# A change to a kernel

A Trainium2 kernel in Tile. Each change is traced through the code before it is run; then its result is given, and at the end why.

## The inputs

From the reference program:

~~~python
D_MODEL = 1024
BATCH = 1
SEQ = 256
DEPTH = 2
GRID_W = 64
CTX_LEN = 256
N_EVEN = (DEPTH + 1) // 2
N_ODD = DEPTH // 2
N_MOD = 9
NORM_EPS = 1e-6
MACARON = 0.5
FFN_HIDDEN = 256 * ((8 * D_MODEL // 3 + 255) // 256)
DA_HEADS = D_MODEL // 128
DA_HEAD_DIM = 64
DA_WIDTH = DA_HEADS * 2 * DA_HEAD_DIM
DA_SUBLN_EPS = 1e-5
Q_BLOCK = 128
ROPE_BASE = 10000.0
SSD_HEAD_DIM = 64
SSD_INNER = D_MODEL
SSD_HEADS = SSD_INNER // SSD_HEAD_DIM
SSD_GROUPS = 2
SSD_STATE = 128
SSD_CONV = 5
SSD_CHUNK = 128
SSD_CONV_DIM = SSD_INNER + 2 * SSD_GROUPS * SSD_STATE
SSD_NORM_EPS = 1e-5
SSD_DT_MIN = 0.001
SSD_DT_MAX = 0.1
EVEN_IN = 3 * DA_WIDTH + SSD_INNER + SSD_CONV_DIM + 2 * SSD_HEADS
EVEN_OUT = DA_WIDTH + SSD_INNER
TM_HEAD = 64
TM_HEADS = D_MODEL // TM_HEAD
TM_DECAY_LORA = 64
TM_AAA_LORA = 64
TM_MV_LORA = 32
TM_GATE_LORA = 160
TM_GN_EPS = 64e-5
kernel_name = 'hybrid_diffattn_ssd_rwkv7_macaron_dit'
_first_inputs = setup_inputs
_narrow_inputs = setup_inputs
~~~

The reference program's inputs, by name, type and shape:

~~~text
x: float32 [1, 256, 1024]
c: float32 [1, 1024]
ctx: float32 [1, 256, 1024]
c_ctx: float32 [1024]
ada_w: float32 [2, 1024, 9216]
ada_b: float32 [2, 9216]
norm_w: float32 [2, 6, 1024]
ffn_w_in: float32 [2, 2, 1024, 5632]
ffn_w_out: float32 [2, 2, 2816, 1024]
ev_w_in: float32 [1, 1024, 5664]
ev_w_out: float32 [1, 2048, 1024]
da_lambda: float32 [1, 4, 64]
da_subln: float32 [1, 128]
ssd_conv_w: float32 [1, 5, 1536]
ssd_conv_b: float32 [1, 1536]
ssd_dt_bias: float32 [1, 2, 16]
ssd_a_log: float32 [1, 2, 16]
ssd_d: float32 [1, 16]
ssd_norm: float32 [1, 1024]
tm_mu: float32 [1, 6, 1024]
tm_w_r: float32 [1, 1024, 1024]
tm_w_k: float32 [1, 1024, 1024]
tm_w_v: float32 [1, 1024, 1024]
tm_w_o: float32 [1, 1024, 1024]
tm_w0: float32 [1, 2, 1024]
tm_w1: float32 [1, 2, 1024, 64]
tm_w2: float32 [1, 2, 64, 1024]
tm_a0: float32 [1, 2, 1024]
tm_a1: float32 [1, 2, 1024, 64]
tm_a2: float32 [1, 2, 64, 1024]
tm_g1: float32 [1, 1024, 160]
tm_g2: float32 [1, 160, 1024]
tm_k_k: float32 [1, 1024]
tm_k_a: float32 [1, 1024]
tm_r_k: float32 [1, 1024]
tm_ln_w: float32 [1, 1024]
tm_ln_b: float32 [1, 1024]
tm_v0: float32 [0, 1024]
tm_v1: float32 [0, 1024, 32]
tm_v2: float32 [0, 32, 1024]
~~~

## The kernel

This version passes the check below. Parts that the changes do not touch are left out, as marked.

~~~python
from contextlib import ExitStack
import math
import numpy as np
import concourse.bass as bass
import concourse.tile as tile
from concourse import mybir
F32 = mybir.dt.float32
F32R = mybir.dt.float32r
AF = mybir.ActivationFunctionType
ALU = mybir.AluOpType
AX = mybir.AxisListType
PSUM = bass.MemoryType.PSUM
D = 1024
T = 512
NF = 2816
NMOD = 9
class Weights:
# ... lines 18 to 37 left out
    def _split(self):
# ... lines 39 to 51 left out
        parts = [K.nc.scalar.copy(out=hi, in_=raw),
# ... lines 53 to 77 left out
class Kern:
# ... lines 79 to 120 left out
    def setup(self):
# ... lines 122 to 141 left out
        for l in range(2):
# ... lines 143 to 147 left out
            c = self.const.tile([128, 120], F32, name=f"cols{l}")
# ... lines 149 to 165 left out
    def ada_chunk(self, l, m, k):
# ... lines 167 to 173 left out
        if k == 7:
            r = self.small.tile([128, 256], F32, tag="adar", name="adar", bufs=2)
            self.nc.scalar.copy(out=r, in_=self.ada_ps)
# ... lines 177 to 188 left out
    def ada_mod(self, l, m, r):
# ... lines 190 to 192 left out
        b = self.bc[l][:, m, :].rearrange("p (j h) -> p j h", h=2).unsqueeze(3).to_broadcast([128, 4, 2, 2])
# ... lines 194 to 198 left out
        elif kind == 1:
            w = self.nwc[l][:, 2 * s, :].unsqueeze(2).to_broadcast([128, 8, 2])
            nc.vector.scalar_tensor_tensor(out=o, in0=o, scalar=1.0, in1=w, op0=ALU.add, op1=ALU.mult)
            self.g[l, s] = o
        else:
            w = self.nwc[l][:, 2 * s + 1, :].unsqueeze(2).to_broadcast([128, 8, 2])
# ... lines 205 to 211 left out
    def ada_gate(self, l, s, streams=(0, 1)):
# ... lines 213 to 215 left out
        for r in streams:
            for h in range(2):
                ps = self.bank((4, 128))
                for k in range(4):
                    nc.tensor.transpose(ps[:, k, :], o[:, 4 * h + k, r:r + 1].to_broadcast([128, 128]), self.ident)
                nc.scalar.copy(out=t[:, r, 512 * h:512 * h + 512], in_=ps.rearrange("p a b -> p (a b)"))
# ... lines 222 to 232 left out
    def start(self):
        nc = self.nc
        def norm(tt):
            x, junk = self.ya[:, tt, :], self.tmp.tile([128, D], F32, tag="xn", name="xn")
            nc.scalar.dma_start(out=x, in_=self.x_src(tt))
            nc.scalar.activation(out=x, in_=x, func=AF.Copy, scale=self.rstd(x, junk))
# ... lines 239 to 242 left out
        def products(j):
            vs = []
            for m in range(2):
# ... lines 246 to 254 left out
                nc.scalar.copy(out=v, in_=ps[0:64, :])
                vs.append(v)
            return vs
        def modulate(j, vs):
            ks = slice(2 * j, 2 * j + 2)
            pt = self.bank((2, 64))
            for m, (o, v) in enumerate(zip((sh, g), vs)):
                nc.tensor.transpose(pt[:, m, :], v, self.ident[0:64, 0:64])
                nc.vector.tensor_tensor(out=o[:, ks], in0=pt[:, m].rearrange("p (i q) -> p i q", q=32)[:, :, 0:2],
                                        in1=self.bc[0][:, m, ks].unsqueeze(2).to_broadcast([128, 2, 2]), op=ALU.add)
            nc.vector.scalar_tensor_tensor(out=g[:, ks], in0=g[:, ks], scalar=1.0, in1=self.nwc[0][:, 0, ks].unsqueeze(2).to_broadcast([128, 2, 2]),
                                           op0=ALU.add, op1=ALU.mult)
            hf = self.tmp.tile([128, 4, 128], F32, tag="hf", name="hf", bufs=2).rearrange("p a b -> p (a b)").rearrange("p (a b) -> p a b", a=2)
            for i in range(2):
                k = 2 * j + i
                x = xt[k // 4][:, k % 4]
                if i:
                    nc.scalar.activation(out=hf[:, i], in_=x, func=AF.Identity, scale=g[:, k, 1:2], bias=sh[:, k, 1:2])
                else:
                    nc.vector.tensor_scalar(out=hf[:, i], in0=x, scalar1=g[:, k, 1:2], scalar2=sh[:, k, 1:2], op0=ALU.mult, op1=ALU.add)
            nc.scalar.copy(out=self.hth[:, ks, 0:256], in_=hf)
# ... lines 276 to 286 left out
        for j in range(4):
# ... lines 288 to 291 left out
            if j == 0:
                for tt in range(2):
                    for h in range(2):
# ... lines 295 to 297 left out
                        nc.scalar.copy(out=xt[h][:, :, tt * 128:tt * 128 + 128], in_=ps)
# ... lines 299 to 315 left out
    def pre(self, tt, l, s, x, out=None):
        xn = self.tmp.tile([128, D], F32, tag="xn", name="xn", bufs=self.xn_bufs)
        rs = self.rstd(x, xn)
        self.nc.scalar.activation(out=xn, in_=x, func=AF.Copy, scale=rs)
        return lambda: self.modulate(tt, l, s, xn, out)
    def modulate(self, tt, l, s, xn, out=None, own=2):
# ... lines 322 to 324 left out
        for h in range(2):
# ... lines 326 to 330 left out
            for k in range(4):
# ... lines 332 to 335 left out
                else:
                    nc.scalar.activation(out=hf[:, k, :], in_=ps[:, k, :], func=AF.Identity, scale=g[:, kk, r:r + 1],
                                         bias=sh[:, kk, r:r + 1])
            if out is None:
                nc.scalar.copy(out=self.hth[:, ks, c], in_=hf)
# ... lines 341 to 410 left out
    def ffn_in(self, l, s, m, c0, n, gh, gl):
        nc = self.nc
        sg, early = [], self.early if m == 0 else None
        for u in range(2):
# ... lines 415 to 421 left out
            for q in range(2):
# ... lines 423 to 428 left out
                else:
# ... lines 430 to 433 left out
                    nc.scalar.copy(out=hi, in_=t)
# ... lines 435 to 437 left out
    def ffn(self, l, s, tts, epi):
# ... lines 439 to 441 left out
        for p, (m0, nk) in enumerate(self.PARTS):
# ... lines 443 to 447 left out
            if p < 2:
                for hf in range(2):
# ... lines 450 to 457 left out
                    for t in range(len(tts)):
                        ya = self.ya[:, t, hf * 512:hf * 512 + 512]
                        if p == 0:
                            nc.scalar.copy(out=ya, in_=acc[t])
# ... lines 462 to 498 left out
def rope_tables():
    rows = 256 // 64
    row = np.repeat(np.arange(rows, dtype=np.float32), 64)
    col = np.tile(np.arange(64, dtype=np.float32), rows)
    inv = (np.float32(HPI) ** (-np.arange(16, dtype=np.float32) / np.float32(16))).astype(np.float32)
    c, s = np.zeros((128, 256), np.float32), np.zeros((128, 256), np.float32)
    for p in range(128):
        d = p % 64
        ang = ((row if d < 32 else col) * inv[d % 16]).astype(np.float32)
# ... lines 508 to 564 left out
def mixer0(K, c, epi, dbg=None):
# ... lines 566 to 568 left out
    with K.ctx_stack() as ctx:
# ... lines 570 to 573 left out
        with side("right", "ssd", 1) as sp, side("right", "ssdc", 2) as vp:
            S = SSD(K, c, sp, vp, scr_pool, xfm)
# ... lines 576 to 589 left out
                vproj(K, vtm, 1)
                for m in (0, 2):
                    proj_fm(K, "z", m, Z.evac)
        if dbg:
            dbg("y", xfm)
        op = ctx.enter_context(side("right", "m0o", 1))
        ofm = [op.tile([128, T], F32, name=f"ofm{h}") for h in range(8)]
        with side("right", "att", 2) as ap:
            Z.sum[1] = op.tile([128, T], F32, name="zsum1")
            rq, rg = attention(K, c, op, ap, vtm, ofm, Z)
        late.close()
        if dbg:
            dbg("att", ofm)
            dbg("yz", xfm)
        K.old = lambda j: mp.tile([128, 2, T], F32R, tag=f"xfm{j}", name="old")
        out0(K, c, op, xfm, ofm, rq, rg, epi)
def consts0(K, ctx):
    mp = ctx.enter_context(K.tc.tile_pool(name="m0k", bufs=1, side="left"))
    def fill():
        with K.tc.tile_pool(name="m0t", bufs=1, side="left", reuse_waits="tile") as cp:
            return consts0_(K, mp, cp)
    return fill
def consts0_(K, mp, cp):
    nc, ins = K.nc, K.ins
    c = {}
    for d, op_mult in enumerate((-1, 1)):
        t = mp.tile([128, 128], F32, name=f"tri{d}")
        nc.gpsimd.affine_select(out=t, in_=K.ones, pattern=[[-op_mult, 128]], compare_op=ALU.is_ge, fill=0.0,
                                base=0, channel_multiplier=op_mult)
        c["tri", d] = t
    rows = cp.tile([96, 128], F32, name="rows0")
    nc.sync.dma_start(out=rows[0:60, :], in_=ins["ssd_conv_w"][0].rearrange("k (m p) -> (k m) p", p=128))
    nc.sync.dma_start(out=rows[60:72, :], in_=ins["ssd_conv_b"][0].rearrange("(m p) -> m p", p=128))
    nc.sync.dma_start(out=rows[72:80, :], in_=ins["ssd_norm"][0].rearrange("(m p) -> m p", p=128))
    nc.sync.dma_start(out=rows[80:81, :], in_=ins["da_subln"])
    ps = K.bank((81,))
    nc.tensor.transpose(ps, rows[0:81, :], K.ident[0:81, 0:81])
    cols = mp.tile([128, 81], F32, name="cols0")
    nc.vector.tensor_copy(cols, ps)
    nc.vector.tensor_scalar(out=cols[:, 0:72], in0=cols[:, 0:72], scalar1=0.5, scalar2=None, op0=ALU.mult)
    c["cw"] = cols[:, 0:60].rearrange("p (k m) -> p k m", k=5)
    c["cb"] = cols[:, 60:72]
    c["nw"] = cols[:, 72:80]
    lam_init = 0.8 - 0.6 * math.exp(-0.3 * 0)
    sub = mp.tile([128, 1], F32, name="subln")
    nc.vector.tensor_scalar(out=sub, in0=cols[:, 80:81], scalar1=1.0 - lam_init, scalar2=None, op0=ALU.mult)
    c["sub"] = sub
    db = cp.tile([128, 16], F32, name="dskip")
    nc.sync.dma_start(out=db, in_=ins["ssd_d"][0].partition_broadcast(128))
    dc = mp.tile([128, 8], F32, name="dcol")
    for h in range(2):
        nc.vector.tensor_copy(dc[64 * h:64 * h + 64, :], db[64 * h:64 * h + 64, :].rearrange("p (q h) -> p h q", h=2)[:, h, :])
    c["d"] = dc
    dtc = mp.tile([128, 2], F32, name="dtc")
    with nc.allow_non_contiguous_dma(reason="32 values"):
        nc.sync.dma_start(out=dtc[96:128, 0:1], in_=ins["ssd_dt_bias"][0].rearrange("d (h o) -> (d h) o", o=1))
        nc.sync.dma_start(out=dtc[96:128, 1:2], in_=ins["ssd_a_log"][0].rearrange("d (h o) -> (d h) o", o=1))
    ac = mp.tile([128, 2], F32, name="acol")
    nc.scalar.activation(out=ac[96:128, 0:1], in_=dtc[96:128, 1:2], func=AF.Exp)
    nc.vector.tensor_scalar(out=ac[96:128, 1:2], in0=ac[96:128, 0:1], scalar1=-1.0, scalar2=None, op0=ALU.mult)
    c["dtb"], c["a"] = dtc[96:128, 0:1], ac[96:128, 1:2]
    lb = cp.tile([128, 4, 64], F32, name="lamb")
    nc.sync.dma_start(out=lb, in_=ins["da_lambda"][0].partition_broadcast(128))
    lp = cp.tile([128, 2, 64], F32, name="lamp")
    lv = lb.rearrange("p (a b) d -> p a b d", b=2)
    nc.vector.tensor_tensor(out=lp, in0=lv[:, :, 0, :], in1=lv[:, :, 1, :], op=ALU.mult)
    ls = cp.tile([128, 4], F32, name="lams")
    nc.vector.tensor_reduce(out=ls[:, 0:2], in_=lp, axis=AX.X, op=ALU.add)
    nc.scalar.activation(out=ls[:, 2:4], in_=ls[:, 0:2], func=AF.Exp)
    lam = mp.tile([128, 2], F32, name="lam")
    nc.gpsimd.memset(lam[:, 0:1], 1.0)
    nc.vector.tensor_tensor(out=ls[:, 0:1], in0=ls[:, 3:4], in1=ls[:, 2:3], op=ALU.subtract)
    nc.vector.tensor_scalar(out=lam[:, 1:2], in0=ls[:, 0:1], scalar1=-lam_init, scalar2=None, op0=ALU.add)
    c["lam"] = lam
    return c
class SSD:
    def __init__(self, K, c, sp, vp, scr_pool, xfm):
        self.K, self.c, self.sp, self.vp, self.xfm = K, c, sp, vp, xfm
        self.scr = scr_pool.tile([32, T], F32, name="acscr")
        self.bfm = [sp.tile([128, T], F32, name=f"bfm{g}") for g in range(2)]
        self.cfm = [sp.tile([128, T], F32, name=f"cfm{g}") for g in range(2)]
        self.btm = sp.tile([128, 2, 4, 128], F32, name="btm")
        self.xtm = [sp.tile([128, 4, 512], F32, name=f"xtm{g}") for g in range(2)]
        self.dtm, self.acs, self.toend, self.cdec = (sp.tile([128, 4, 32], F32, name=n) for n in ("dtm", "acs", "toend", "cdec"))
    def steps(self, tp):
        K, nc, c = self.K, self.K.nc, self.c
        dtm, acs, toend, cdec = self.dtm, self.acs, self.toend, self.cdec
        (wh, wl) = K.W.get(("dt",))
        ps = K.bank()
        for k in range(8):
            K.mm3(ps, wh[:, k, :], wl[:, k, :], K.hth[:, k, :], K.htl[:, k, :], k == 0, k == 7)
        s = slice(96, 128)
        u = tp.tile([128, 4, T], F32, name="dtw")
        nc.scalar.activation(out=u[s, 0, :], in_=ps[s, :], func=AF.Identity, bias=c["dtb"])
        nc.scalar.activation(out=u[s, 1, :], in_=u[s, 0, :], func=AF.Abs)
        nc.scalar.activation(out=u[s, 1, :], in_=u[s, 1, :], func=AF.Exp, scale=-1.0)
        nc.scalar.activation(out=u[s, 1, :], in_=u[s, 1, :], func=AF.Ln, bias=1.0)
        nc.vector.scalar_tensor_tensor(out=u[s, 2, :], in0=u[s, 0, :], scalar=0.0, in1=u[s, 1, :], op0=ALU.max, op1=ALU.add)
        nc.vector.tensor_scalar(out=u[s, 3, :], in0=u[s, 2, :], scalar1=c["a"], scalar2=None, op0=ALU.mult)
        pt = K.bank((4, 2, 32))
        for t in range(4):
            for w in range(2):
                nc.tensor.transpose(pt[:, t, w, :], u[s, 2 + w, t * 128:t * 128 + 128], K.ident[s, s])
        dta = tp.tile([128, 4, 32], F32, name="dta")
        nc.vector.tensor_copy(dtm, pt[:, :, 0, :])
        nc.vector.tensor_copy(dta, pt[:, :, 1, :])
        rows = tp.tile([32, 2, T], F32, name="acsr")
        for t in range(4):
            pr = K.bank((2, 128))
            for d in range(2):
                nc.tensor.matmul(pr[0:32, d, :], lhsT=dta[:, t, :], rhs=c["tri", d], start=True, stop=True)
            nc.vector.tensor_scalar(out=rows[:, :, t * 128:t * 128 + 128], in0=pr[0:32], scalar1=-1.0, scalar2=None, op0=ALU.mult)
        for d in range(2):
            nc.gpsimd.dma_start(out=self.scr[d * 16:d * 16 + 16, :], in_=rows[d * 16:d * 16 + 16, d, :])
        pa = [K.bank((4, 16)) for _ in range(2)]
        for d in range(2):
            nc.tensor.matmul(pa[d], lhsT=c["tri", d], rhs=dta[:, :, d * 16:d * 16 + 16], start=True, stop=True)
        ptot = K.bank((4, 32))
        nc.tensor.matmul(ptot, lhsT=K.ones, rhs=dta, start=True, stop=True)
        for d in range(2):
            nc.vector.tensor_scalar(out=acs[:, :, d * 16:d * 16 + 16], in0=pa[d], scalar1=-1.0, scalar2=None, op0=ALU.mult)
        nc.vector.tensor_tensor(out=toend, in0=ptot, in1=acs, op=ALU.add)
        nc.scalar.activation(out=toend, in_=toend, func=AF.Exp)
        nc.vector.tensor_tensor(out=toend, in0=toend, in1=dtm, op=ALU.mult)
        nc.scalar.activation(out=cdec, in_=ptot, func=AF.Exp)
    def conv(self, m, ps):
        K, nc, c = self.K, self.K.nc, self.c
        pv = ps.rearrange("p (a b) -> p a b", a=2)
        cv = self.vp.tile([128, 2, 256], F32, tag="cv", name="cv")
        nc.scalar.activation(out=cv, in_=pv, func=AF.Identity, scale=c["cw"][:, 2, m:m + 1], bias=c["cb"][:, m:m + 1])
        for k in (0, 1, 3, 4):
            o = slice(max(0, 2 - k), min(256, 258 - k))
            i = slice(max(0, k - 2), min(256, 254 + k))
            nc.vector.scalar_tensor_tensor(out=cv[:, :, o], in0=pv[:, :, i], scalar=c["cw"][:, k, m:m + 1], in1=cv[:, :, o],
                                           op0=ALU.mult, op1=ALU.add)
        dst = self.xfm[m] if m < 8 else (self.bfm[m - 8] if m < 10 else self.cfm[m - 10])
        th = self.vp.tile([128, T], F32, tag="th", name="th", bufs=1)
        cv = cv.rearrange("p a b -> p (a b)")
        nc.scalar.activation(out=th, in_=cv, func=AF.Tanh)
        nc.vector.scalar_tensor_tensor(out=dst, in0=th, scalar=1.0, in1=cv, op0=ALU.add, op1=ALU.mult)
        if m >= 10:
            return
        tm = self.xtm[m // 4][:, :, (m % 4) * 128:(m % 4) * 128 + 128] if m < 8 else self.btm[:, m - 8]
        pt = K.bank((4, 128))
        for t in range(4):
            nc.tensor.transpose(pt[:, t, :], dst[:, t * 128:t * 128 + 128], K.ident)
        nc.scalar.copy(out=tm, in_=pt)
    def group(self, gp, g):
        K, nc, c, xfm = self.K, self.K.nc, self.c, self.xfm
        bfm, cfm, btm, xtm = self.bfm[g], self.cfm[g], self.btm[:, g], self.xtm[g]
        cols = lambda d: slice(d * 16 + g * 8, d * 16 + g * 8 + 8)
        def scaled(eng, t, w, d):
            x = gp.tile([128, 8, 64], F32, tag="xw", name="xw", bufs=3)
            eng.tensor_tensor(out=x, in0=xtm[:, t, :].rearrange("p (h e) -> p h e", h=8),
                              in1=w[:, t, cols(d)].unsqueeze(2).to_broadcast([128, 8, 64]), op=ALU.mult)
            return x
        hs = {}
        for n in range(3):
            for d, seq in ((0, (0, 1, 2, 3)), (1, (1, 0, 3, 2))):
                t = seq[n]
                ps = K.bank((8, 64))
                nc.tensor.matmul(ps, lhsT=btm[:, t, :], rhs=scaled(nc.vector, t, self.toend, d), start=True, stop=True)
                h = gp.tile([128, 8, 64], F32, tag=f"hs{d}{n}", name=f"hs{d}{n}")
                if n == 0:
                    nc.scalar.copy(out=h, in_=ps)
                else:
                    nc.vector.tensor_tensor(out=h, in0=hs[d, t], in1=self.cdec[:, t, cols(d)].unsqueeze(2).to_broadcast([128, 8, 64]),
                                            op=ALU.mult)
                    nc.vector.tensor_tensor(out=h, in0=h, in1=ps, op=ALU.add)
                hs[d, seq[n + 1]] = h
        for t in (1, 0, 2, 3):
            ts = slice(t * 128, t * 128 + 128)
            pc = K.bank((128,))
            nc.tensor.matmul(pc, lhsT=bfm[:, ts], rhs=cfm[:, ts], start=True, stop=True)
            terms = []
            for d in range(2):
                cbm = gp.tile([128, 128], F32, tag="cbm", name="cbm", bufs=4)
                nc.vector.tensor_tensor(out=cbm, in0=c["tri", d], in1=pc, op=ALU.mult)
# ... lines 768 to 778 stand in the diff
                    nc.scalar.activation(out=ab, in_=ab, func=AF.Exp, scale=-1.0)
                    nc.gpsimd.tensor_tensor(out=ab, in0=ab, in1=cfm[:, ts].unsqueeze(1).to_broadcast([128, 8, 128]), op=ALU.mult)
                    terms.append((hs[d, t], ab))
            for q in range(4):
                py = K.bank((128,))
                for n, (l, r) in enumerate(terms):
                    for hh in range(2):
                        h = 2 * q + hh
                        nc.tensor.matmul(py[64 * hh:64 * hh + 64, :], lhsT=l[:, h, :], rhs=r[:, h, :], start=(n == 0), stop=(n == len(terms) - 1))
                f = 4 * g + q
                nc.vector.scalar_tensor_tensor(out=xfm[f][:, ts], in0=xfm[f][:, ts], scalar=c["d"][:, f:f + 1], in1=py,
                                               op0=ALU.mult, op1=ALU.add)
class Gate:
    def __init__(self, K, c, zp, xfm):
        self.K, self.c, self.zp, self.xfm = K, c, zp, xfm
        self.sum = {0: zp.tile([128, T], F32, name="zsum0")}
    def evac(self, m, ps):
        nc, xfm = self.K.nc, self.xfm[m]
        sz = self.zp.tile([128, T], F32, tag="sz", name="sz")
        nc.scalar.activation(out=sz, in_=ps, func=AF.Tanh, scale=0.5)
        nc.vector.scalar_tensor_tensor(out=sz, in0=sz, scalar=1.0, in1=ps, op0=ALU.add, op1=ALU.mult)
        nc.vector.scalar_tensor_tensor(out=xfm, in0=xfm, scalar=0.5, in1=sz, op0=ALU.mult, op1=ALU.mult)
        s = self.sum[m // 4]
        if m % 4 == 0:
            nc.scalar.activation(out=s, in_=xfm, func=AF.Square)
        else:
            nc.scalar.activation(out=sz, in_=xfm, func=AF.Square)
            nc.gpsimd.tensor_tensor(out=s, in0=s, in1=sz, op=ALU.add)
    def scale(self, rg):
        for g in range(2):
            rms_cols(self.K, self.K.bank((4,)), self.sum[g], rg[:, :, g], 512)
def vproj(K, vtm, hf):
    nc = K.nc
    acc = [K.bank(other=True) for _ in range(2)] + [K.bank(long=True) for _ in range(2)]
    for k in range(0, 8, 2):
        wh, wl = K.W.get(("v", hf, k))
        for q in range(2):
            for t in range(4):
                ts = slice(t * 128, t * 128 + 128)
                K.mm3(acc[t], K.hth[:, k + q, ts], K.htl[:, k + q, ts], wh[:, q, :], wl[:, q, :], k + q == 0, k + q == 7)
    for t in range(4):
        nc.scalar.copy(out=vtm[:, t, hf * 512:hf * 512 + 512], in_=acc[t])
def attention(K, c, op, ap, vtm, ofm, Z):
    nc = K.nc
    ssp = K.bank((8, 4), name="attss", long=True)
    rq, rg = (op.tile([128, 4, n], F32, name=f"rms{n}") for n in (8, 2))
    pob = K.bank((2, 256), name="attpv", long=True)
    qk = {}
    for n in ("cos", "sin"):
        c[n] = op.tile([128, 256], F32, name=n)
        nc.sync.dma_start(out=c[n], in_=K.ins["rope_" + n])
    def rope(name):
        def evac(m, ps):
            t = ap.tile([128, 256], F32, tag="lat", name="lat", bufs=1)
            nc.scalar.activation(out=t, in_=ps[:, 256:512], func=AF.Copy, scale=0.125 if name == "q" else 1.0)
            u = ap.tile([128, 256], F32, tag="rope", name="rope")
            nc.vector.stream_shuffle(u, t, [(i + 16) % 32 for i in range(32)])
            nc.vector.tensor_tensor(out=u, in0=u, in1=c["sin"], op=ALU.mult)
            nc.vector.tensor_tensor(out=t, in0=t, in1=c["cos"], op=ALU.mult)
            o = ap.tile([128, T], F32, tag="qk", name="qk", bufs=1)
            nc.scalar.activation(out=o[:, 0:256], in_=ps[:, 0:256], func=AF.Copy, scale=0.125 if name == "q" else 1.0)
            nc.vector.tensor_tensor(out=o[:, 256:512], in0=t, in1=u, op=ALU.add)
            w = ap.tile([128, 2, T], F32R, tag=f"{name}w", name="qkw", bufs=3)
            lo = ap.tile([128, T], F32R, tag="ql", name="ql", bufs=3) if name == "q" else None
            for j in range(2):
                s, z = slice(64 * j, 64 * j + 64), slice(64 - 64 * j, 128 - 64 * j)
                nc.scalar.copy(out=w[s, j], in_=o[s])
                if name == "q":
                    nc.scalar.copy(out=w[z, j], in_=o[s])
                nc.vector.tensor_tensor(out=lo[s] if name == "q" else w[z, j], in0=o[s], in1=w[s, j].bitcast(F32), op=ALU.subtract)
            qk[name, m] = w, lo
        return evac
    def scores(h, lat, j):
        k, qs, nk = qk["k", h][0], slice((2 * lat + j) * 128, (2 * lat + j) * 128 + 128), 512 if lat else 256
        q, ql = qk["q", h]
        mx = ap.tile([128, 2], F32, tag="mx", name="mx", bufs=4)
        sm = ap.tile([128, 2], F32, tag="sm", name="sm", bufs=4)
        ps_ = []
        for m in range(2):
            ps = K.bank((nk,))
# ... lines 859 to 863 left out
            nc.scalar.activation(out=p[:, 0:nk], in_=ps, func=AF.Exp, bias=mx[:, m:m + 1], accum_out=sm[:, m:m + 1])
            ps_.append(p[:, 0:nk])
        return h, lat, j, nk, sm, ps_
    def apply(h, lat, j, nk, sm, ps_):
# ... lines 868 to 878 left out
        nc.scalar.copy(out=at[0][:, 0:nk // 128, j * 128:j * 128 + 128], in_=pt)
# ... lines 880 to 895 left out
    for h in range(8):
# ... lines 897 to 900 left out
        for lat in range(2):
            for j in range(2):
                u = scores(h, lat, j)
                if h == 7 and lat and j:
                    Z.scale(rg)
# ... lines 906 to 910 left out
def rms_cols(K, ps, sq, out, n):
# ... lines 912 to 915 left out
    nc.gpsimd.tensor_tensor(out=out, in0=out, in1=K.mhalf.to_broadcast([128, 4]), op=ALU.pow)
def out0(K, c, mp, xfm, ofm, rq, rg, epi):
    tc, nc = K.tc, K.nc
    with tc.tile_pool(name="out0", bufs=1, reuse_waits="tile") as op, tc.tile_pool(name="out0h", bufs=8, reuse_waits="tile") as K.gp:
# ... lines 920 to 923 left out
        def split(k):
            if k < 8:
                src, row, col = ofm[k], rq[:, :, k:k + 1], c["sub"]
            else:
                src, row, col = xfm[k - 8], rg[:, :, (k - 8) // 4:(k - 8) // 4 + 1], c["nw"][:, k - 8:k - 7]
            ps = K.bank(other=bool(K.other))
            for t in range(4):
                nc.tensor.transpose(ps[:, t * 128:t * 128 + 128], row[:, t].to_broadcast([128, 128]), K.ident)
            nc.vector.scalar_tensor_tensor(out=src, in0=src, scalar=col, in1=ps, op0=ALU.mult, op1=ALU.mult)
            ab = K.gp.tile([128, 2, T], F32R, tag="g", name="ohl")
            a, b = ab[:, 0], ab[:, 1]
            nc.scalar.copy(out=a, in_=src)
            nc.vector.tensor_tensor(out=b, in0=src, in1=a.bitcast(F32), op=ALU.subtract)
            hl[k] = (a, b)
        for p, ks_ in enumerate(OUT0):
# ... lines 939 to 943 left out
            for hf in range(2):
# ... lines 945 to 952 left out
                for t in range(4):
                    ya = K.ya[:, t, hf * 512:hf * 512 + 512]
                    if p == 0:
                        nc.scalar.copy(out=ya, in_=acc[t])
# ... lines 957 to 977 left out
DECAY = math.exp(-0.5)
# ... lines 979 to 1032 left out
class Mixer1:
# ... lines 1034 to 1094 left out
    def consts(self):
# ... lines 1096 to 1104 left out
        self.col = {}
# ... lines 1106 to 1109 left out
        for n, src, k in srcs:
            nc.sync.dma_start(out=rows[r:r + k, :], in_=src)
            self.col[n] = (r, k)
# ... lines 1113 to 1115 left out
        cols = mp.tile([128, 104], F32, name="cols1")
        nc.vector.tensor_copy(cols, ps)
        self.col = {n: cols[:, r:r + k] for n, (r, k) in self.col.items()}
        h = mp.tile([128, 32], F32, name="halves")
        nc.vector.tensor_scalar(out=h[:, 0:8], in0=self.col["k_a"], scalar1=0.5, scalar2=None, op0=ALU.mult)
        nc.vector.tensor_scalar(out=h[:, 8:16], in0=self.col["k_a"], scalar1=-0.5, scalar2=1.0, op0=ALU.mult, op1=ALU.add)
        nc.vector.tensor_scalar(out=h[:, 16:32], in0=self.col["a0"], scalar1=0.5, scalar2=None, op0=ALU.mult)
        self.col["ka_h"], self.col["ka_1"], self.col["a0h"] = h[:, 0:8], h[:, 8:16], h[:, 16:32]
# ... lines 1124 to 1140 left out
    def blend(self, s, idx, xx, ks, m, hi, lo):
        nc, hp, mu = self.nc, self.hp, self.col["mu"]
# ... lines 1143 to 1146 left out
        nc.scalar.copy(out=hi[:, ks, c], in_=m)
# ... lines 1148 to 1170 left out
    def project(self):
# ... lines 1172 to 1217 left out
        def store(name):
            def evac(m, ps, n):
                t = ap.tile([128, T], F32, tag="st", name="st", bufs=3)
                nc.scalar.copy(out=t[:, 0:n], in_=ps)
                nc.scalar.dma_start(out=self.scr[name][m * 128:m * 128 + 128, :], in_=t[:, 0:n])
                if name == "k":
                    sq = ap.tile([128, T], F32, tag="sq", name="sq", bufs=2)
                    nc.scalar.activation(out=sq, in_=t, func=AF.Square, scale=self.col["k_k"][:, m:m + 1])
# ... lines 1226 to 1245 left out
        nc.scalar.copy(out=self.a1, in_=ps)
        mh, ml = mix(5, 5, lat)
        ps = single(("g1", 0), mh, ml, 256, 256)
        nc.scalar.activation(out=self.sg1[0], in_=ps, func=AF.Tanh, scale=0.5)
        ps = single(("g1", 32), mh, ml, 256, 256)
        nc.scalar.activation(out=self.sg1[1][96:128, :], in_=ps[96:128, :], func=AF.Tanh, scale=0.5)
# ... lines 1252 to 1255 left out
    def values(self, pool):
        K, nc = self.K, self.nc
        for hf in range(2):
# ... lines 1259 to 1267 left out
            for t in range(4):
                o = st[:, 512 * t:512 * t + 512]
                nc.scalar.copy(out=o, in_=acc[t])
# ... lines 1271 to 1275 left out
    def state(self, s, pool):
        t = lambda name, *shape: pool.tile([128, *shape], F32, tag=name, name=name)
        return {"s": s, "ZS": [t(f"zs{par}", 2, 2, 768) for par in range(2)], "BT": [t(f"bt{par}", 2, 2, 7, 64) for par in range(2)],
                "BR": t("br", 2, 2, 4, 64), "FX": t("fx", 2, 2, 8), "BO": t("bonus", 2, 256), "AB": t("ab", 32, 64)}
# ... lines 1280 to 1314 left out
    def rates(self, st, q, a2):
# ... lines 1316 to 1328 left out
        for d in range(2):
            pa = K.bank()
            nc.tensor.matmul(pa, lhsT=a2[d][:, q * 128:q * 128 + 128], rhs=self.a1, start=True, stop=True)
            nc.scalar.activation(out=TA[:, d], in_=pa, func=AF.Tanh, scale=0.5, bias=self.col["a0h"][:, 8 * d + ft:8 * d + ft + 1])
        yield
        nc.vector.scalar_tensor_tensor(out=kk, in0=k, scalar=self.col["k_k"][:, ft:ft + 1], in1=kk, op0=ALU.mult, op1=ALU.mult)
        for d in range(2):
            nc.scalar.activation(out=KD[:, d], in_=TA[:, d], func=AF.Identity, scale=self.col["ka_h"][:, ft:ft + 1], bias=self.col["ka_1"][:, ft:ft + 1])
# ... lines 1337 to 1339 left out
    def factors(self, st, q, d, w2, a2):
# ... lines 1341 to 1348 left out
        nc.scalar.activation(out=TH, in_=ps, func=AF.Tanh, scale=0.5)
        nc.scalar.activation(out=TH, in_=TH, func=AF.Identity, bias=1.0)
# ... lines 1351 to 1359 left out
        for j in range(2):
# ... lines 1361 to 1364 left out
            for E, sign in ((W, -1), (U, 1)):
                nc.scalar.activation(out=E[:, pos[j]:pos[j] + 4, :].rearrange("p c t -> p (c t)"), in_=rev(cb), func=AF.Exp,
                                     scale=sign * (-1) ** d * DECAY / 2)
# ... lines 1368 to 1372 left out
        nc.scalar.copy(out=BK[:, :, 2, :], in_=BK[:, :, 0, :])
# ... lines 1374 to 1386 left out
        else:
# ... lines 1388 to 1392 left out
            nc.vector.scalar_tensor_tensor(out=KD[:, 0, 256:], in0=r, scalar=self.col["r_k"][:, ft:ft + 1], in1=KD[:, 0, 256:],
# ... lines 1394 to 1396 left out
            nc.scalar.copy(out=st["BO"][:, q, :], in_=pb)
            yield
    def scores(self, st, q, d):
# ... lines 1400 to 1407 left out
        def diag(par, u, ps):
            h0, h1 = (slice(64 * par + h, 64 * par + h + 32) for h in (0, 32))
            nc.scalar.copy(out=AB[h0, u:u + 4, :], in_=ps[h0, :, 0:64])
            nc.scalar.copy(out=AB[h1, u:u + 4, 0:32], in_=ps[h1, :, 32:64])
        mask = lambda a, x, n: self.masks[a, x].unsqueeze(1).to_broadcast([64, 4, n])
# ... lines 1413 to 1426 left out
        for par in range(2):
# ... lines 1428 to 1431 left out
            nc.scalar.copy(out=BT[par][:, d, q], in_=pt)
            yield
    def rebase(self, st):
        for d in range(2):
            for q in range(2):
                for par in range(2):
                    p, z = half(par), st["ZS"][par]
                    for x, n, c in ((z[p, d, q, 64:256], slice(0, 3), 64), (z[p, d, q, 256:768], slice(3, 7), 128)):
                        x = x.rearrange("p (n c) -> p n c", c=c)
                        self.nc.gpsimd.tensor_tensor(out=x, in0=x, in1=st["FX"][p, d, q, n].unsqueeze(2).to_broadcast([64, n.stop - n.start, c]), op=ALU.mult)
                        yield
    @steps(38)
    def invert(self, st):
# ... lines 1445 to 1459 left out
        for j in range(31):
# ... lines 1461 to 1466 left out
            for t, (i0, i1) in zip(ts, parts):
                nc.vector.tensor_tensor(out=t, in0=a[:, i0:i1, j:j + 1].to_broadcast([128, i1 - i0, w]),
                                        in1=x[:, j:j + 1, 0:w].to_broadcast([128, i1 - i0, w]), op=ALU.mult)
# ... lines 1470 to 1484 left out
        for b in range(2):
# ... lines 1486 to 1489 left out
            for r0, r1 in R:
                nc.scalar.copy(out=cp[r1, us[b], :], in_=ps[b][r1])
# ... lines 1492 to 1500 left out
    def modulation(self, m):
# ... lines 1502 to 1522 left out
        nc.scalar.copy(out=r, in_=ps)
        K.ada_mod(1, m, r)
    @steps(18)
    def recur(self, st):
# ... lines 1527 to 1533 left out
        for n in range(8):
            sv, k0 = SV[n], 64 * n if n < 4 else 256 + 128 * (n - 4)
            z = {}
            for d in range(2):
                if 0 < n < 7:
                    F[d] = tile(f"f{d}")
                    for par, p, o in half2:
                        nc.gpsimd.tensor_tensor(out=F[d][p], in0=sv[p, par, d], in1=FX[p, d, :, n - 1:n].to_broadcast([64, 2, 64]), op=ALU.mult)
# ... lines 1542 to 1549 left out
                nc.scalar.copy(out=z[d], in_=A[:, 0])
# ... lines 1551 to 1576 left out
            if n >= 4:
                for d in range(2):
# ... lines 1579 to 1585 left out
                    nc.scalar.copy(out=y, in_=B[:, n % 2])
# ... lines 1587 to 1592 left out
    def output(self, st):
# ... lines 1594 to 1612 left out
        nc.scalar.copy(out=G, in_=pg)
        for q in range(2):
            nc.scalar.activation(out=GW[:, q], in_=pg[:, q], func=AF.Copy, scale=self.col["ln_w"][:, 2 * s + q:2 * s + q + 1])
# ... lines 1616 to 1621 left out
        for q in range(2):
            nc.vector.scalar_tensor_tensor(out=G[:, q], in0=st["BO"][:, q], scalar=self.col["ln_b"][:, 2 * s + q:2 * s + q + 1], in1=G[:, q],
# ... lines 1624 to 1634 left out
        nc.gpsimd.tensor_tensor(out=rr, in0=rr, in1=K.mhalf.unsqueeze(1).to_broadcast([128, 4, 2]), op=ALU.pow)
        pr = K.bank((4, 128), other=True)
        for j in range(4):
            for i in range(2):
                nc.tensor.matmul(pr[half(i), j, :], lhsT=rr[:, j, i:i + 1].to_broadcast([128, 64]), rhs=K.ident, start=True, stop=True)
        nc.vector.tensor_tensor(out=Y, in0=Y, in1=pr.rearrange("p j t -> p (j t)"), op=ALU.mult)
        (nc.vector if s == 3 else nc.gpsimd).tensor_tensor(out=q2(Y), in0=q2(Y), in1=G, op=ALU.add)
        if s == 3:
            hi, lo = self.lasto = [self.mp.tile([128, 2, 256], F32R, tag=f"aw{j}", name="lasto") for j in range(2)]
            nc.scalar.copy(out=hi, in_=q2(Y))
# ... lines 1645 to 1651 left out
    def early_o(self, pool):
# ... lines 1653 to 1659 left out
        ab = old(pool, "ab", 32, 64)
        blocks += [ab[:, 0:1024], ab[:, 1024:2048], old(pool, "br", 4, 4 * 64)]
# ... lines 1662 to 1668 left out
        def weight(k):
# ... lines 1670 to 1678 left out
            nc.scalar.copy(out=hi, in_=raw)
            nc.gpsimd.tensor_tensor(out=lo, in0=raw, in1=hi.bitcast(F32), op=ALU.subtract)
            ws[k] = [x.rearrange("p (a b) -> p a b", a=2) for x in (hi, lo)]
        def output(k):
            o = g.tile([128, 256], F32, tag=("w20", "w21", "a20", "a21")[k % 4], name="o")
            nc.sync.dma_start(out=o, in_=self.oscr[k * 128:k * 128 + 128, :])
            nc.scalar.copy(out=pairs[k][:, 0], in_=o)
# ... lines 1686 to 1691 left out
        for t in range(2):
# ... lines 1693 to 1700 left out
            for hf in range(2):
                nc.scalar.copy(out=self.y[t][:, hf], in_=acc[hf])
# ... lines 1703 to 1798 left out
~~~

## The check

Each version is built for the chip and then run in the instruction-level simulator with its race detector on. The run must end, and the outputs must be finite and agree with the reference within bounds. A version can fail by a data race, a semaphore race, a deadlock, NaN or inf, wrong values, a read of memory that it has not written, or a refusal by the build. The simulator fills memory that was never written with NaN and refuses most reads of bytes that still belong to an earlier tile. Tile gives a tile its slot at its first write; tiles of one tag take their slots in the order in which the code first writes them, while other ready work may be reordered; a deadlock over slots is found when the kernel is built.

## Change 1, to the kernel above

~~~diff
--- before.py
+++ after.py
@@ -768,11 +768,11 @@
                 ab = gp.tile([128, 8, 128], F32, tag="ab", name="ab", bufs=3)
                 nc.sync.dma_start(out=ab, in_=self.scr[cols(d), ts].partition_broadcast(128))
                 e = gp.tile([128, 8, 128], F32, tag="e", name="e", bufs=2)
-                nc.vector.tensor_tensor(out=e, in0=ab, in1=self.acs[:, t, cols(d)].unsqueeze(2).to_broadcast([128, 8, 128]), op=ALU.max)
                 for h in range(8):
                     col = d * 16 + g * 8 + h
-                    nc.scalar.activation(out=e[:, h, :], in_=e[:, h, :], func=AF.Exp, scale=-1.0, bias=self.acs[:, t, col:col + 1])
-                nc.vector.tensor_tensor(out=e, in0=e, in1=cbm.unsqueeze(1).to_broadcast([128, 8, 128]), op=ALU.mult)
+                    nc.scalar.activation(out=e[:, h, :], in_=ab[:, h, :], func=AF.Exp, scale=-1.0, bias=self.acs[:, t, col:col + 1])
+                nc.vector.scalar_tensor_tensor(out=e, in0=e, scalar=1.0, in1=cbm.unsqueeze(1).to_broadcast([128, 8, 128]),
+                                               op0=ALU.min, op1=ALU.mult)
                 x = scaled(nc.gpsimd, t, self.dtm, d)
                 terms.append((x, e))
                 if (d, t) in hs:
~~~

### Trace

1. The diff has one hunk, inside `group`, in the loop over `t` and `d`.
 - It removes the vector `max` of `ab` against `self.acs` into `e`.
 - The eight `Exp` activations now read `ab[:, h, :]` instead of `e[:, h, :]`, with the same scale and bias, and still write `e[:, h, :]`.
 - The final `tensor_tensor` multiply by `cbm` becomes `scalar_tensor_tensor` with `min` 1.0, then `mult`. Tags `ab` (bufs 3), `e` (bufs 2) and `cbm` (bufs 4) keep their shapes and counts. No PSUM bank and no hand-written semaphore is touched.

2. Who writes `e` before its first read? The first write was the `max`; it is now the activation for h=0. Trips h=0, h=3 and h=7 write columns 0:128, 384:512 and 896:1024 of each partition's 1024 values. Together the eight writes cover all of `e` before the vector instruction reads it, so nothing unwritten is read.

3. Is `ab` complete when ScalarE reads it? The DMA fills all eight heads from `self.scr[cols(d), ts]`. For g=0, d=0 these are rows 0:8; for g=1, d=1 they are rows 24:32. The wait that belonged to the vector reader now belongs to the activations, and Tile derives it from the tile access. That closes the read after write.

4. Can the later in-place `nc.scalar.activation(out=ab, in_=ab, ... scale=-1.0)` spoil the new reads? It stands after the eight activations on the same engine, and its write overlaps their reads, so Tile records the hazard. ScalarE is strict FIFO by the Trainium skill's page on TensorE. The Pool multiply into `ab` depends on that exponential. When `(d, t)` is absent from `hs`, `ab` is released after the eight reads. For t=1 the backward direction starts its sequence there, so that absence occurs. Neither case loses data.

5. Do the slots still turn over? Per (t, d) there is one `ab` and one `e`. Four terms per pair of `t` values use the two `e` slots in rotation, and the `py` matmuls of one `t` consume both before the next `t` needs them. Replacing the vector reader of `ab` by the activations adds no cycle.

6. Is the new vector operation legal? `e` is [128, 8, 128], `cbm.unsqueeze(1).to_broadcast` has that shape, and 1.0 is an immediate. Both inputs are in SBUF and start at partition 0. It is a form the kernel uses elsewhere, with two different ALU operations, and every operand is fp32.

7. Is the algebra equal? Before: exp(A_j - max(A_i, A_j)) = min(exp(A_j - A_i), 1), with A_j the bias on the partition and A_i the row value in `ab`. After: the same minimum, taken behind the exponential. For finite values both give the same result up to rounding, and masked entries meet a zero of `cbm`.

8. Is the exponential itself still finite? `toend` and `rows` show A as minus the cumulative sum of `dta`, with `dta` = softplus(...) times `c["a"]`, and `c["a"]` = -exp(a_log). A is therefore nonnegative and grows along the chunk. For d=0, partition j=127 and column i=0, the exponent is A_127 - A_0, a sum of 127 positive terms; d=1 mirrors this. The removed `max` held every exponent at or below 0. The new one is bounded only by the chunk's total decay.

9. How large is that total? fp32 exp overflows near 88.7, which needs a mean step near 0.70. The constants give `SSD_DT_MAX = 0.1`. With a decay rate of 16, the usual upper end, 127 × 0.1 × 16 = 203. A rate of 7 already gives 89. The initial values of `ssd_a_log` and the bias are not printed, so the range is an assumption. With 32 head-directions, and a projection added to the bias before the softplus, one that exceeds 88.7 is likely.

10. What does the overflow do? `e` receives +inf in masked entries. The vector minimum turns inf into 1, and 1 times the mask's 0 is 0, so outputs would stay finite and right. Yet the infinity is written to `e` on the way, and the check lists inf on the way as a failure. The Trainium skill does not say how the simulator treats an intermediate infinity.

11. Weighing: ordering, slots, legality and algebra close. The only open fault is step 8's unclamped exponential, met at the first (t, d) whose chunk decay passes 88.7. It does not depend on the schedule, only on the inputs and on the finiteness check. The forecast is an infinity written by `Exp` into `e`, with real doubt because the final `min` would hide it from the outputs.

Verdict before the run: it produces NaN or inf (chance of passing: 36 in 100).

### Result

The version produced NaN or inf.

~~~text
NonfiniteError: dt.float32@ab_3958_set+256:[[1024, 128], [1, 128]]_acted has 913 nonfinite elements, 5.572509765625%
~~~

## Trying a fix

Steps 8 to 10 found it. In `ab_3958_set+256:[[1024, 128], [1, 128]]_acted`, offset 256 is head h=2 of `ab`; 913 of 16384 results of that `Exp` are nonfinite (5.57 percent). The exponent needs its bound ahead of `Exp`; Pool can supply it, leaving VectorE's removed pass removed.

~~~diff
--- before.py
+++ after.py
@@ -769,7 +769,8 @@
                 nc.sync.dma_start(out=ab, in_=self.scr[cols(d), ts].partition_broadcast(128))
                 e = gp.tile([128, 8, 128], F32, tag="e", name="e", bufs=2)
+                nc.gpsimd.tensor_tensor(out=e, in0=ab, in1=self.acs[:, t, cols(d)].unsqueeze(2).to_broadcast([128, 8, 128]), op=ALU.max)
                 for h in range(8):
                     col = d * 16 + g * 8 + h
-                    nc.scalar.activation(out=e[:, h, :], in_=ab[:, h, :], func=AF.Exp, scale=-1.0, bias=self.acs[:, t, col:col + 1])
+                    nc.scalar.activation(out=e[:, h, :], in_=e[:, h, :], func=AF.Exp, scale=-1.0, bias=self.acs[:, t, col:col + 1])
                 nc.vector.scalar_tensor_tensor(out=e, in0=e, scalar=1.0, in1=cbm.unsqueeze(1).to_broadcast([128, 8, 128]),
                                                op0=ALU.min, op1=ALU.mult)
~~~

Each `Exp` again receives an exponent at or below 0, so its results stay within 1 up to table error, and the fused `min` and mask remain. All operands of the Pool `max` are fp32 in SBUF, with a broadcast like that of `scaled`. The `e` slot it waits for is freed by matmuls that need only earlier Pool work, so no cycle arises. The remaining risk is a refusal of `max` on Pool, which no printed line shows. Chance of passing: 90 in 100.

The patched version was refused by the build.

~~~text
AssertionError: tensor_tensor on nc.gpsimd: max with in0 dt.float32, in1 dt.float32 and out dt.float32 has no Pool-engine datapath: with a floating-point out the Pool engine runs only pow, or add, subtract and mult on floating-point inputs (neuron-cc: NCC_IBIR766 "the Pool engine only supports pow/add/subtract/mult for float TensorTensor", or NCC_IXCG966 / NCC_IXCG083 when in0 is a 32- or 64-bit integer); use nc.vector.tensor_tensor
  line 1797, in kernel: model(tc, nc, ins, out)
  line 1765, in model: mixer0(K, c(), step(0, 1, 0, 2))
  line 585, in mixer0: S.group(gp, 0)
  line 771, in group: nc.gpsimd.tensor_tensor(out=e, in0=ab, in1=self.acs[:, t, cols(d)].unsqueeze(2).to_broadcast([128, 8, 128]), op=ALU.max)
~~~

### A second try, on top of the first

The run shows that the first try's patch fell short: the kernel was not built, so its cause is neither confirmed nor refuted. The message points at line 771, the `max` added on `nc.gpsimd`: in a `tensor_tensor` with fp32 inputs and output, Pool runs only pow, add, subtract and mult. The suggested `nc.vector.tensor_tensor` would put back the very pass that the change removes. A repair has to bound the exponent ahead of `Exp` by other means. Since exp(-max(A_i - A_j, 0)) equals min(exp(A_j - A_i), 1), Pool can subtract `self.acs` from `ab` into `e`, ScalarE can apply `Relu`, and `Exp` with scale -1.0 then needs no bias and no loop over heads. A `Relu` straight from `ab` would need the values of `self.acs` negated as its bias.

~~~diff
--- before.py
+++ after.py
@@ -769,8 +769,7 @@
                 nc.sync.dma_start(out=ab, in_=self.scr[cols(d), ts].partition_broadcast(128))
                 e = gp.tile([128, 8, 128], F32, tag="e", name="e", bufs=2)
-                nc.gpsimd.tensor_tensor(out=e, in0=ab, in1=self.acs[:, t, cols(d)].unsqueeze(2).to_broadcast([128, 8, 128]), op=ALU.max)
-                for h in range(8):
-                    col = d * 16 + g * 8 + h
-                    nc.scalar.activation(out=e[:, h, :], in_=e[:, h, :], func=AF.Exp, scale=-1.0, bias=self.acs[:, t, col:col + 1])
+                nc.gpsimd.tensor_tensor(out=e, in0=ab, in1=self.acs[:, t, cols(d)].unsqueeze(2).to_broadcast([128, 8, 128]), op=ALU.subtract)
+                nc.scalar.activation(out=e, in_=e, func=AF.Relu)
+                nc.scalar.activation(out=e, in_=e, func=AF.Exp, scale=-1.0)
                 nc.vector.scalar_tensor_tensor(out=e, in0=e, scalar=1.0, in1=cbm.unsqueeze(1).to_broadcast([128, 8, 128]),
                                                op0=ALU.min, op1=ALU.mult)
~~~

Pool's `subtract` is on the message's own list, and it gives A_i - A_j. `Relu` zeroes the masked negatives, so `Exp` sees nothing above 0 and cannot overflow; the fused `min` and mask stay. No tile or slot is added, and the order of ScalarE's in-place steps rests on Tile's dependencies. The new risk is `Relu`, which no printed line uses, though the Trainium skill's page on ScalarE lists it among the cheap functions present in every table set. Chance of passing: 90 in 100.

The patched version passed the check.

The run confirms that a bounded exponent cures the fault for the check, though no chip ran the patched version. In the patched version Pool `subtract`, `Relu` and the unbiased `Exp` were tested together. The patch gives up the change's eight direct reads of `ab` and the bias inside `Exp`; VectorE still makes one pass over `e` here. With `Exp` bounded, the fused `min` is nearly idle. `ab`'s other `Exp` needs no mending: A is nonnegative there.

## Why change 1 failed

The deciding rule is the checker's: an infinite activation result is refused, before `op0=ALU.min` can act. Until the change, the vector `max` protected these lines.

By the code's arithmetic, min(inf, 1) × 0 is 0, so a chip's outputs would likely be right (not run).

On a chip. Only the checker objects to this; by the code and the pages no harm to the result on a chip follows (not run).

The trace in hindsight. Step 8 decided it, and step 10 followed the infinity to `e` and saw that `min` and the zero mask would hide it from the outputs. One clause of step 10 is false as a quotation: the printed check lists "NaN or inf" and finite outputs, and does not say that an inf on the way fails. Step 9 rested on a guessed decay rate and bias, because the inputs' initial values are not printed; the result settles that some exponent passes the overflow limit. It also settles step 10's doubt: the simulator refuses an infinite activation result even where a later instruction would clamp it. Step 2 describes head-by-head first writes of `e`, and steps 3 and 4 describe direct reads of `ab` by those eight activations; the patched version has neither, so its pass does not test them; the failing run reported no fault of that kind before it stopped.

To carry over. When a clamp is moved from before an `Exp` to after it, bound the exponent over every element, masked ones included: this check refuses an infinite activation result even if a later `min` and a zero mask would remove it. When the clamp moves to another engine, check that the engine has the operation for that dtype.
